# A change to a kernel

A Trainium2 kernel in Tile. Each change is traced through the code before it is run; then its result is given, and at the end why.

## The inputs

From the reference program:

~~~python
D_MODEL = 1024
BATCH = 1
SEQ = 512
DEPTH = 1
N_MEM = 256
GDN_HEADS = 8
GDN_DK = 128
GDN_DV = 128
GDN_KW = GDN_HEADS * GDN_DK
GDN_VW = GDN_HEADS * GDN_DV
SHORT_CONV = 4
CHUNK = 64
CONV_CH = D_MODEL
CONV_WIDTH = 31
XATTN_HEADS = 4
XATTN_HD = D_MODEL // XATTN_HEADS
D_FF = 2816
QKV_W = 2 * GDN_KW + GDN_VW
IN_SIZES = (QKV_W, GDN_VW, GDN_HEADS, GDN_HEADS, 2 * CONV_CH, 2 * D_MODEL)
IN_WIDTH = QKV_W + GDN_VW + 2 * GDN_HEADS + 2 * CONV_CH + 2 * D_MODEL
DN_ALPHA = (2 * DEPTH) ** 0.25
DN_BETA = (8 * DEPTH) ** -0.25
LN_EPS = 1e-5
RMS_EPS = 1e-6
_first_inputs = first_inputs
_narrow_inputs = first_inputs
HEAD_DIM = 64
RET_HEADS = 8
NSA_HEADS = 8
NSA_KV_HEADS = 2
NSA_GROUP = NSA_HEADS // NSA_KV_HEADS
D_RET = RET_HEADS * HEAD_DIM
D_NSA = NSA_HEADS * HEAD_DIM
D_MIX = D_RET + D_NSA
D_KV = NSA_KV_HEADS * HEAD_DIM
N_BRANCH = 3
RET_CHUNK = 128
ROPE_THETA = 10000.0
CMP_BLOCK = 32
CMP_STRIDE = 16
CMP_HIDDEN = 256
SLC_BLOCK = 64
SLC_TOPK = 16
EPS = 1e-6
def setup_inputs(seed=0):
    out = dict(first_inputs(seed))
    for name, value in second_inputs(seed + 1).items():
        if name != "x":
            out[name + "_2"] = value
    for name, value in third_inputs(seed + 2).items():
        if name != "x":
            out[name + "_3"] = value
    return out
def setup_inputs(seed=0):
    import zlib
    import numpy as np
    out = dict(_drawn_inputs(seed))
    spreads = {}
    factors = {'b_gate_3': 8.0}
    for name, (base, spread) in spreads.items():
        noise = np.random.default_rng([zlib.crc32(name.encode()), seed]).standard_normal(out[name].shape)
        drawn = base * np.exp(spread * noise) if base else spread * noise
        out[name] = __import__('jax').numpy.asarray(drawn.astype(out[name].dtype))
    for name, factor in factors.items():
        out[name] = (out[name] * factor).astype(out[name].dtype)
    return out
~~~

## The kernel

This version passes the check below. Parts that the changes do not touch are left out, as marked.

~~~python
import math
from contextlib import ExitStack
import numpy as np
import concourse.bass as bass
import concourse.tile as tile
from concourse import mybir
from concourse._compat import with_exitstack
FT = mybir.dt.float32
FR = mybir.dt.float32r
AF = mybir.ActivationFunctionType
OP = mybir.AluOpType
AX = mybir.AxisListType
PSUM = bass.MemoryType.PSUM
DRAM = bass.MemoryType.DRAM
T = 512
D = 1024
FF = 2816
ALPHA = 2.0 ** 0.25
# ... lines 19 to 24 stand in the diff
    j = np.arange(128)[None, :]
    m = np.zeros((12, 128, 128), f32)
    m[0] = p == j
    m[1] = p <= j
# ... lines 29 to 44 left out
    rope = np.concatenate([c, c, -s, s], 1).reshape(4, 128, 128).transpose(1, 0, 2)
# ... lines 46 to 49 left out
    cr, sr, cc, sc = (np.asarray(v, f32) for v in (np.cos(ar), np.sin(ar), np.cos(ac), np.sin(ac)))
# ... lines 51 to 61 left out
    cneg = np.where(valid > 0, 0.0, NEG).astype(f32)
# ... lines 63 to 72 left out
class Act:
    def __init__(self, make, per=2):
        self.make, self.per, self.tiles = make, per, {}
    def pair(self, i):
        if i not in self.tiles:
            self.tiles[i] = (self.make(), self.make())
        return self.tiles[i]
    def hi(self, k):
        return self.pair(k // self.per)[0][:, k % self.per]
# ... lines 82 to 88 stand in the diff
    def nm(x):
# ... lines 90 to 115 stand in the diff
        PE.matmul(o, lhsT, rhs, start=start, stop=stop)
    def mm3(o, lh, rh, start, stop):
        pe_ns[0] += 650.0
        PE.matmul(o, lh[1], rh[0], start=start, stop=False)
        PE.matmul(o, lh[0], rh[1], start=False, stop=False)
        PE.matmul(o, lh[0], rh[0], start=False, stop=stop)
    def run(*gens):
        for g in gens:
            for _ in g:
                pass
    def seq(*gens):
        for g in gens:
            yield from g
    def interleave(*weighted):
        live = [[g, w, 0.0] for g, w in weighted]
        while live:
            it = min(live, key=lambda e: e[2] / e[1])
            before = pe_ns[0]
            try:
                next(it[0])
            except StopIteration:
                live.remove(it)
# ... lines 138 to 147 stand in the diff
    def columns(rows):
        r = t1()
        V.memset(r, 0.0)
        at = 0
        for key, src in rows:
            n, w = src.shape
# ... lines 154 to 158 left out
        c = cpool.tile([128, 128], FT, name=nm("cols"))
        A.copy(c, p[:, :128])
        for key, src in rows:
# ... lines 162 to 167 left out
        S.dma_start(t, bass.AP(tensor=ap.tensor, offset=ap.offset, ap=[[0, 128], [1, n]]))
        return t
    def wide_row(name):
        t = slot(FT, (128, D))
        ap = a[name]
        S.dma_start(t, bass.AP(tensor=ap.tensor, offset=ap.offset, ap=[[0, 128], [1, D]]))
        return t
# ... lines 175 to 193 stand in the diff
        for kk in range(2):
            p = tbank()
            for j in range(4):
                PE.transpose(p[:, j], x[:, (4 * kk + j) * 128:(4 * kk + j + 1) * 128], ident)
# ... lines 198 to 201 left out
    def inv_sqrt(o, x, scale, eps, n):
        V.tensor_scalar(o, x, scale, eps, OP.mult, OP.add)
        G.tensor_tensor(o, o, nhalf[:, :n], OP.pow)
    def layer_norm_rows(y, g, b):
        st = tiny((128, 2, 6))
        for i in range(2):
            V.bn_stats(st[:, i], y[:, i * 512:(i + 1) * 512])
        mv = tiny((128, 2))
        V.bn_aggr(mv, st)
        r = tiny((128, 1))
# ... lines 212 to 222 stand in the diff
                h, l = wload(src, k0, kn, c0 + f * 128, n * 128)
                for i in range(n):
                    for k in range(kn):
                        cs = slice(i * 128, (i + 1) * 128)
                        mm3(ps[i], (h[:, k, cs], l[:, k, cs]), (act.hi(k0 + k), act.lo(k0 + k)),
                            k0 + k == 0, k0 + k == nk - 1)
                yield
            for i in range(n):
                consume(f + i, ps[i])
            f += n
            yield
    def token_proj(src, c0, cn, act, nk, consume, tail=0):
        ps = [bank() for _ in range(4)]
        per = max(1, min(nk, 1024 // cn))
        chunks = [(k0, min(per, nk - k0)) for k0 in range(0, nk, per)]
        held = []
# ... lines 239 to 244 left out
        for i, (k0, kn) in enumerate(chunks):
# ... lines 246 to 249 left out
            for tt in range(4):
                part(tt, k0, kn, h, l)
            yield
        for tt in range(4):
            for w in held:
# ... lines 255 to 261 stand in the diff
            y = slot(FT, (128, D))
            S.dma_start(y, rows[tt])
            ys.append(y)
        return ys
# ... lines 266 to 272 stand in the diff
        def first(tt, p):
            V.scalar_tensor_tensor(ys[tt][:, :512], ys[tt][:, :512], alpha, p, OP.mult, OP.add)
        def second(tt, p):
            y = ys[tt]
            V.scalar_tensor_tensor(y[:, 512:], y[:, 512:], alpha, p, OP.mult, OP.add)
            if norm is not None:
# ... lines 279 to 289 left out
        yield from token_proj(src, 0, 512, act, nk, first)
        yield from token_proj(src, 512, 512, act, nk, second, tail=3)
    def rms_rows(y):
        junk = slot(FT, (128, D))
        ss = tiny((128, 1))
        A.activation(junk, y, AF.Square, accum_out=ss)
# ... lines 296 to 302 stand in the diff
            ps = []
            for w, c0 in ((wg, gc), (wu, uc)):
                pp = [bank(), bank()]
                ps.append(pp)
                for kh in range(2):
                    hi, lo = wload(w, 4 * kh, 4, c0 + fp * 128, 256)
# ... lines 309 to 314 left out
            for f in range(2):
                sg = t2()
                A.activation(sg, ps[0][f], AF.Silu)
                V.scalar_tensor_tensor(sg, sg, scale, ps[1][f], OP.mult, OP.mult)
                split(sg, h.hi(fp + f), h.lo(fp + f), G)
# ... lines 320 to 326 stand in the diff
        def part(c0):
            def consume(tt, p):
                y = ys[tt][:, c0:c0 + 512]
                V.scalar_tensor_tensor(y, y, ALPHA, p, OP.mult, OP.add)
# ... lines 331 to 341 stand in the diff
            y = slot(FT, (128, D))
            S.dma_start(y, xr[tt * 128:(tt + 1) * 128])
            to_act(y, act, tt)
            x_dram.setdefault("x", []).append(xr[tt * 128:(tt + 1) * 128])
            yield
    KC = {}
    def setup_columns():
# ... lines 349 to 365 left out
        c = cpool.tile([128, 4], FT, name="c4")
        A.copy(c, p[:, :4])
        for i, key in enumerate(("qn2", "ksn", "kwn", "kcn2")):
            cols[key] = c[:, i:i + 1]
        yield
    def tap31(j, c):
# ... lines 372 to 382 stand in the diff
                h, l = wload(w, 0, 8, base + c * 128, 128)
                for k in range(8):
# ... lines 385 to 404 stand in the diff
                p = tbank()
                for j in range(4):
                    c = 4 * kk + j
                    PE.transpose(p[:, j], cv["out"][c // 2][:, c % 2, tt * 128:(tt + 1) * 128], ident)
                A.copy(y[:, kk * 512:(kk + 1) * 512].rearrange("p (j d) -> p j d", j=4), p)
# ... lines 410 to 428 left out
    gd = {}
    def gdn_gates():
        w = dram_w("w_in")
        act = acts["b1_1"]
        dtb, alog = bcast_row("gdn_dt_bias", 8), bcast_row("gdn_a_log", 8)
        h, l = wload(w, 0, 8, 4096, 16)
# ... lines 435 to 441 stand in the diff
            PE.transpose(pt[:, tt, :16], ab[:16, tt * 128:(tt + 1) * 128], ident[:16, :16])
        small = cpool.tile([128, 12, 32], FT, name="gsmall")
        def sm(i):
            return small[:, i].rearrange("p (c h) -> p c h", c=4)
        A.activation(sm(0), pt[:, :, 8:16], AF.Sigmoid)
        V.tensor_tensor(sm(1), pt[:, :, 0:8], dtb[:, None, :].to_broadcast([128, 4, 8]), OP.add)
# ... lines 448 to 472 left out
        A.activation(small[:, 8], small[:, 8], AF.Exp)
        A.activation(small[:, 9], pc[:, 32:64], AF.Exp)
        gd.update(beta=sm(0), gc=sm(5), egc=sm(6), negc=sm(7), kd=sm(8), egl=sm(9))
# ... lines 476 to 493 stand in the diff
            A.activation(x, p, AF.Copy, scale=tap(3))
# ... lines 495 to 556 stand in the diff
            G.tensor_tensor(C, mt, b4(lev[i]), OP.mult)
# ... lines 558 to 575 stand in the diff
                yield
# ... lines 577 to 585 stand in the diff
                A.activation(o[:, c], p[:, 1], AF.Copy, scale=gd["egc"][:, c, h:h + 1])
# ... lines 587 to 598 stand in the diff
            if c < 3:
                Sn = t1()
                if c:
                    V.scalar_tensor_tensor(Sn, Sx, gd["egl"][:, c, h:h + 1], p[:, 1], OP.mult, OP.add)
# ... lines 603 to 610 left out
        s_ = t2((128, 4, 128))
        A.activation(s_, o, AF.Square)
        r = tiny((128, 4))
# ... lines 614 to 619 stand in the diff
            mm3(pz, (hw[:, k], lw[:, k]), (act.hi(k), act.lo(k)), k == 0, k == 7)
# ... lines 621 to 672 stand in the diff
    def mem_kv():
        w = dram_w("w_xkv")
        mem = a["mem"].rearrange("o t d -> (o t) d")
        act = Act(lambda: slot(FR, (128, 4, 256)), 4)
        for tt in range(2):
            y = slot(FT, (128, D))
# ... lines 679 to 697 left out
        for hf in range(2):
            ps = [bank(), bank()]
# ... lines 700 to 711 left out
    def soft(ps, P_, gate=None):
        m = tiny((128, 1))
        V.reduce_max(m, ps, axis=AX.X, negate=True)
        s_ = tiny((128, 1))
        A.activation(P_, ps, AF.Exp, bias=m, scale=1.0, accum_out=s_)
# ... lines 717 to 721 left out
    def cross_attention():
# ... lines 723 to 727 left out
        def consume(f, p):
# ... lines 729 to 731 left out
        def head(h):
            po = [bank(), bank()]
            for tt in range(4):
# ... lines 735 to 738 left out
                P_ = t2()
# ... lines 740 to 756 left out
    n2 = {}
    W2 = {"rq": 0, "rk": 512, "rv": 1024, "rg": 1536, "nq": 2048, "ng": 2560, "ck": 3072, "cv": 3200, "sk": 3328,
          "gl": 3840}
    def head_rms(p, nh):
        s_ = t2((128, 8, 64))
# ... lines 762 to 766 left out
    def nsa_keys():
# ... lines 768 to 771 left out
        def consume(tt, p):
# ... lines 773 to 786 left out
    def nsa_queries():
        w = dram_w("w_in_2")
        act = acts["b1_4"]
        n2["q"] = [slot(FT) for _ in range(2)]
        def consume(tt, p):
            pv = p.rearrange("p (h d) -> p h d", h=8)
            r = head_rms(pv, 8)
            q = t2((128, 8, 64))
            V.tensor_tensor(q, pv, r[:, :, None].to_broadcast([128, 8, 64]), OP.mult)
            V.tensor_scalar(q, q, 0.125, None, OP.mult)
            pt = tbank()
            for j in range(4):
                PE.transpose(pt[:, j], q[:, 2 * j:2 * j + 2].rearrange("p u d -> p (u d)"), ident)
            for j in range(2):
                A.activation(n2["q"][j][:, :, tt * 128:(tt + 1) * 128], pt[:, 2 * j:2 * j + 2], AF.Copy,
                             scale=cols["qn2"])
        yield from token_proj(w, W2["nq"], 512, act, 8, consume)
    def nsa_gates():
        w = dram_w("w_in_2")
        act = acts["b1_4"]
        h, l = wload(w, 0, 8, W2["gl"], 24)
        p = bank()
        for k in range(8):
            mm3(p[:24], (h[:, k], l[:, k]), (act.hi(k), act.lo(k)), k == 0, k == 7)
        s_ = t2()
        A.activation(s_[:24], p[:24], AF.Sigmoid, bias=cols["bg2"][:24])
        pt = tbank()
        for tt in range(4):
            PE.transpose(pt[:, tt, :24], s_[:24, tt * 128:(tt + 1) * 128], ident[:24, :24])
        g = cpool.tile([128, 4, 24], FT, name="nsag")
        A.copy(g, pt[:, :, :24])
        n2["gate"] = g
        yield
    def compress():
# ... lines 821 to 824 left out
        raw = []
        def consume(f, p):
# ... lines 827 to 831 left out
        for i, nmx in enumerate(("k", "v")):
# ... lines 833 to 843 left out
            for g in range(2):
                p = bank()
                mm(p, dup[:, g], raw[i])
                for par in range(2):
                    ps_ = slice(par * 64, (par + 1) * 64)
                    src = p[ps_, par:par + 1]
# ... lines 850 to 875 left out
            if nmx == "k":
                s_ = t2()
# ... lines 878 to 890 left out
            else:
                vc = cpool.tile([64, 64], FT, name="vc")
                A.copy(vc, p[:64, :64])
                n2["vc"] = vc
            yield
        cm = slot(FT, (128, 2, 4, 2, 64))
        S.dma_start(cm, a["k_cmp"])
# ... lines 898 to 904 stand in the diff
            nk = (tt + 1) * 128
            for hp in range(2):
                h = 2 * j + hp
                hs = slice(hp * 64, (hp + 1) * 64)
                p = tbank((128, T))
                mm(p[:, :64], q[hs, ts_], n2["kc"][hs])
                P_ = t1()
# ... lines 912 to 914 left out
                s_ = tiny((128, 1))
# ... lines 916 to 926 left out
                for b in range(2):
# ... lines 928 to 930 left out
                    P_ = t2()
# ... lines 932 to 943 left out
        V.tensor_mul(u, po, n2["ng"][j // 2][:, j % 2])
        split(u, n2["act"].hi(4 + j), n2["act"].lo(4 + j))
        yield
    def ret_qk(key, c0):
        w = dram_w("w_in_2")
        act = acts["b1_4"]
        n2[key] = [slot(FT) for _ in range(2)]
        def consume(tt, p):
            pv = p.rearrange("p (h u d) -> p h u d", h=8, u=2)
            o, s_ = t2((128, 8, 2, 32)), t2((128, 8, 2, 32))
# ... lines 954 to 966 left out
    def ret_v():
        w = dram_w("w_in_2")
        n2["rv"] = [slot(FT) for _ in range(2)]
        def consume(tt, p):
            A.copy(n2["rv"][tt // 2][:, tt % 2], p)
        yield from token_proj(w, W2["rv"], 512, acts["b1_4"], 8, consume)
    def silu_proj(key, c0):
        w = dram_w("w_in_2")
        tiles = []
        n2[key] = tiles
        def consume(f, p):
            if f % 2 == 0:
                tiles.append(slot(FT))
# ... lines 980 to 986 stand in the diff
            hs = slice(hp * 64, (hp + 1) * 64)
            dec = t2()
            S.dma_start(dec, a["k_decay"][h])
            for st in range(4):
                n = T - st * 128
                p = tbank((128, T))
                mm(p[:, :n], k[hs, st * 128:(st + 1) * 128], q[hs, st * 128:])
                at = t2()
# ... lines 995 to 997 left out
        of = t2()
# ... lines 999 to 1004 left out
        on = t2((128, 8, 64))
# ... lines 1006 to 1015 left out
    n3 = {}
    def na_qk(key, c0, scale):
        tiles = []
        n3[key] = tiles
        def consume(f, p):
            if f % 2 == 0:
                tiles.append(slot(FT))
            A.activation(tiles[f // 2][:, f % 2], p, AF.Copy, scale=scale)
        yield from feature_proj(dram_w("w_in_3"), c0, 4, acts["b2"], 8, consume)
    def na_v():
        n3["v"] = [slot(FT) for _ in range(2)]
        def consume(tt, p):
            A.copy(n3["v"][tt // 2][:, tt % 2], p)
        yield from token_proj(dram_w("w_in_3"), 1024, 512, acts["b2"], 8, consume)
    def rpb_tables():
        scr = dpool.tile([120, 64, 128], FT, name="rpbscr")
        z = t1()
        V.memset(z, 0.0)
        S.dma_start(z[:120, 48:79], a["na_rpb_3"].rearrange("o h r c -> (o h r) c"))
        S.dma_start(scr, z[:120, None, :].to_broadcast([120, 64, 128]))
        win = cpool.tile([128, 64], FT, name="win")
# ... lines 1037 to 1043 stand in the diff
            hs = slice(hp * 64, (hp + 1) * 64)
            tab = slot(FT, (128, 14, 64))
            scr = n3["scr"]
            for hf in range(2):
                src = scr[h * 15:h * 15 + 1, 0:1, 0:1]
                S.dma_start(tab[hf * 64:(hf + 1) * 64],
# ... lines 1050 to 1052 left out
            for tt in range(4):
# ... lines 1054 to 1056 left out
                P_ = t2()
# ... lines 1058 to 1060 left out
                s_ = tiny((128, 1))
# ... lines 1062 to 1076 left out
    def mla_latents():
# ... lines 1078 to 1083 left out
        def consume(tt, p):
            ts_ = slice(tt * 128, (tt + 1) * 128)
            s_ = t2()
# ... lines 1087 to 1106 left out
    def rope32(o, x, tt, nh):
# ... lines 1108 to 1110 left out
        s_ = t2((128, 8, 2, 2, 8))
# ... lines 1112 to 1117 left out
    def mla_up():
# ... lines 1119 to 1128 left out
        for tt in range(4):
# ... lines 1130 to 1155 left out
            G.tensor_copy(kr[:, :, 64:], n3["kpe"][:, tt][:, None, :].to_broadcast([128, 8, 32]))
            for i in range(2):
                p = tbank()
                for j in range(4):
                    PE.transpose(p[:96, j], kr[:, 4 * i + j], ident)
                for j in range(2):
# ... lines 1162 to 1168 stand in the diff
            q, k = n3["mq"][j][:96, hp], n3["mk"][j][:96, hp]
            for tt in range(4):
                ts_ = slice(tt * 128, (tt + 1) * 128)
                p = tbank((128, T))
                mm(p, q[:, ts_], k)
                P_ = t2()
                soft(p, P_)
                yield
                p = tbank()
                for kt in range(4):
                    PE.transpose(p[:, kt], P_[:, kt * 128:(kt + 1) * 128], ident)
                pt = t2((128, 4, 128))
                A.copy(pt, p)
                for kt in range(4):
                    mm(po[hs, ts_], n3["mv"][kt // 2][:, kt % 2, h], pt[:, kt], kt == 0, kt == 3)
# ... lines 1184 to 1245 stand in the diff
    "w_mix_out", "ln2_g", "ln2_b", "w_xq", "w_xkv", "w_xo", "ln3_g", "ln3_b", "ffn2_wg", "ffn2_wu", "ffn2_wd", "ln4_g",
    "ln4_b", "norm_w_2", "w_in_2", "ret_norm_w_2", "q_norm_w_2", "k_norm_cmp_2", "k_norm_slc_2", "k_norm_win_2",
    "cmp_pos_k_2", "cmp_w1_k_2", "cmp_w2_k_2", "cmp_pos_v_2", "cmp_w1_v_2", "cmp_w2_v_2", "b_gate_2", "w_out_2",
    "w_in_3", "b_gate_3", "na_rpb_3", "mla_q_norm_3", "mla_w_uq_3", "mla_kv_norm_3", "mla_w_ukv_3", "w_branch_na_3",
    "w_branch_mla_3", "w_out_3", "ln1_g_3", "ln1_b_3", "w_ffn_in_3", "w_ffn_out_3", "ln2_g_3", "ln2_b_3",
# ... lines 1251 to 1266 left out
~~~

## The check

Each version is built for the chip and then run in the instruction-level simulator with its race detector on. The run must end, and the outputs must be finite and agree with the reference within bounds. A version can fail by a data race, a semaphore race, a deadlock, NaN or inf, wrong values, a read of memory that it has not written, or a refusal by the build. The simulator fills memory that was never written with NaN and refuses most reads of bytes that still belong to an earlier tile. Tile gives a tile its slot at its first write; tiles of one tag take their slots in the order in which the code first writes them, while other ready work may be reordered; a deadlock over slots is found when the kernel is built.

## Change 1, to the kernel above

~~~diff
--- before.py
+++ after.py
@@ -19,6 +19,8 @@
 LN_EPS = 1e-5
 RMS_EPS = 1e-6
 NEG = -1e30
+MARKS = None
+CONV_LATER = 0
 def shape_constants():
     f32 = np.float32
     p = np.arange(128)[:, None]
@@ -82,7 +84,7 @@
     def lo(self, k):
         return self.pair(k // self.per)[1][:, k % self.per]
 @with_exitstack
-def kernel_body(ctx: ExitStack, tc: tile.TileContext, a: dict, out: bass.AP, upto=99, manual=False):
+def kernel_body(ctx: ExitStack, tc: tile.TileContext, a: dict, out: bass.AP, upto=99):
     nc = tc.nc
     V, A, G, PE, S = nc.vector, nc.scalar, nc.gpsimd, nc.tensor, nc.sync
     n_names = [0]
@@ -90,26 +92,45 @@
         n_names[0] += 1
         return f"{x}{n_names[0]}"
     cpool = ctx.enter_context(tc.tile_pool(name="cpool", bufs=1))
-    spool = ctx.enter_context(tc.tile_pool(name="spool", bufs=30))
-    wpool = ctx.enter_context(tc.tile_pool(name="wpool", bufs=3))
-    tpool = ctx.enter_context(tc.tile_pool(name="tpool", bufs=10))
+    xpool = ctx.enter_context(tc.tile_pool(name="xpool", bufs=8))
     ypool = ctx.enter_context(tc.tile_pool(name="ypool", bufs=10))
-    psum = ctx.enter_context(tc.tile_pool(name="psum", bufs=5, space=PSUM))
     dpool = ctx.enter_context(tc.tile_pool(name="dpool", bufs=1, space=DRAM))
-    if manual:
-        ctx.enter_context(tc.manual_schedule())
-    def slot(dt=FR, shape=(128, 2, T)):
-        return spool.tile(list(shape), dt, tag="s", name=nm("s"))
+    now = {}
+    class phase:
+        def __init__(self, banks, work, lo=None):
+            self.banks, self.work, self.lo = banks, work, lo or V
+        def __enter__(self):
+            self.stack = ExitStack()
+            self.ps = self.stack.enter_context(tc.tile_pool(name=nm("ps"), bufs=1, space=PSUM, reuse_waits="tile"))
+            self.sb = self.stack.enter_context(tc.tile_pool(name=nm("sb"), bufs=1, reuse_waits="tile"))
+            self.before = dict(now)
+            now["ps"] = self.ps
+            now["lo"] = self.lo
+            now.update({("ps", t): self.ps for t in self.banks})
+            now.update({("psn", t): n for t, n in self.banks.items()})
+            now.update({("sb", t): (self.sb, n) for t, n in self.work.items()})
+            return self
+        def __exit__(self, *e):
+            self.stack.close()
+            now.clear()
+            now.update(self.before)
+    def work(tag, shape, dt=FT):
+        pool, n = now["sb", tag]
+        return pool.tile(list(shape), dt, tag=tag, name=nm(tag), bufs=n)
+    def slot(dt=FR, shape=(128, 2, T), tag="m"):
+        return work(tag, shape, dt)
+    def xslot():
+        return xpool.tile([128, 2, T], FR, tag="x", name=nm("x"))
     def t2(shape=(128, T), dt=FT):
-        return tpool.tile(list(shape), dt, tag="t2", name=nm("t2"))
+        return work("t2", shape, dt)
     def t1(shape=(128, 128), dt=FT):
         return ypool.tile(list(shape), dt, tag="t1", name=nm("t1"))
     def tiny(shape):
-        return ypool.tile(list(shape), FT, tag="tiny", name=nm("tiny"), bufs=16)
-    def bank(shape=(128, T)):
-        return psum.tile(list(shape), FT, tag="mm", name=nm("mm"), bufs=5)
+        return ypool.tile(list(shape), FT, tag="tiny", name=nm("tiny"), bufs=24)
+    def bank(shape=(128, T), tag="pj"):
+        return now["ps", tag].tile(list(shape), FT, tag=tag, name=nm("mm"), bufs=now["psn", tag])
     def tbank(shape=(128, 4, 128)):
-        return psum.tile(list(shape), FT, tag="tp", name=nm("tp"), bufs=3)
+        return bank(shape, "tp")
     pe_ns = [0.0]
     def mm(o, lhsT, rhs, start=True, stop=True):
         pe_ns[0] += 300.0
@@ -138,10 +159,8 @@
                 continue
             it[2] += pe_ns[0] - before + 50.0
             yield
-    sq = cpool.tile([128, 12, 128], FT, name="sq")
-    S.dma_start(sq, a["k_squares"])
-    ident, triu, gneg, cneg, ones = sq[:, 0], sq[:, 1], sq[:, 2], sq[:, 3], sq[:, 11]
-    lev = [sq[:, 4 + i] for i in range(7)]
+    ident = cpool.tile([128, 128], FT, name="ident")
+    S.dma_start(ident, a["k_squares"][:, 0])
     nhalf = cpool.tile([128, 8], FT, name="nhalf")
     V.memset(nhalf, -0.5)
     cols = {}
@@ -175,19 +194,16 @@
     def dram_w(name):
         ap = a[name]
         return ap.rearrange("o r c -> (o r) c") if len(ap.shape) == 3 else ap
-    def wload(src, k0, kn, c0, cn):
-        n = kn * cn
-        raw = wpool.tile([128, 1024], FT, tag="wr", name=nm("wr"), bufs=4)
-        hi = wpool.tile([128, 1024], FR, tag="wh", name=nm("wh"), bufs=4)
-        lo = wpool.tile([128, 1024], FR, tag="wl", name=nm("wl"), bufs=4)
-        rv, hv, lv = (t[:, :n].rearrange("p (k c) -> p k c", k=kn) for t in (raw, hi, lo))
-        S.dma_start(rv, src[k0 * 128:(k0 + kn) * 128, c0:c0 + cn].rearrange("(k p) c -> p k c", p=128))
-        A.copy(hi[:, :n], raw[:, :n])
-        V.tensor_sub(lo[:, :n], raw[:, :n], hi[:, :n].bitcast(FT))
-        return hv, lv
     def split(src, hi, lo, eng=None):
         A.copy(hi, src)
         (eng or V).tensor_sub(lo, src, hi.bitcast(FT))
+    def wload(src, k0, kn, c0, cn):
+        n = kn * cn
+        raw, hi, lo = work("wr", (128, 1024)), work("wh", (128, 1024), FR), work("wl", (128, 1024), FR)
+        rv, hv, lv = (t[:, :n].rearrange("p (k c) -> p k c", k=kn) for t in (raw, hi, lo))
+        S.dma_start(rv, src[k0 * 128:(k0 + kn) * 128, c0:c0 + cn].rearrange("(k p) c -> p k c", p=128))
+        split(raw[:, :n], hi[:, :n], lo[:, :n], now["lo"])
+        return hv, lv
     def new_act():
         return Act(slot)
     def to_act(x, act, tt):
@@ -212,11 +228,11 @@
         inv_sqrt(r, mv[:, 1:2], 1.0, LN_EPS, 1)
         V.scalar_tensor_tensor(y, y, mv[:, 0:1], g, OP.subtract, OP.mult)
         V.scalar_tensor_tensor(y, y, r, b, OP.mult, OP.add)
-    def feature_proj(src, c0, nf, act, nk, consume):
+    def feature_proj(src, c0, nf, act, nk, consume, tag="pj"):
         f = 0
         while f < nf:
             n = min(2, nf - f)
-            ps = [bank() for _ in range(n)]
+            ps = [bank(tag=tag) for _ in range(n)]
             step = 8 // n if nk > 8 // n else nk
             for k0 in range(0, nk, step):
                 kn = min(step, nk - k0)
@@ -255,7 +271,7 @@
                 part(tt, *w)
             consume(tt, ps[tt])
             yield
-    x_dram = {}
+    x_dram, acts = {}, {}
     def residual(rows):
         ys = []
         for tt in range(4):
@@ -266,7 +282,7 @@
     def block_out(act, nk, src, ys, alpha, norm, key, dest=None):
         if norm is not None:
             g, b = wide_row(norm[0]), wide_row(norm[1])
-        new = new_act()
+        new = Act(xslot)
         acts[key] = new
         if key == "b1_4":
             nw = wide_row("norm_w_2")
@@ -296,7 +312,6 @@
         r = tiny((128, 1))
         inv_sqrt(r, ss, 1.0 / D, RMS_EPS, 1)
         return r
-    acts = {}
     def swiglu(act, wg, gc, wu, uc, scale, h, f0, f1):
         wg, wu = dram_w(wg), dram_w(wu)
         for fp in range(f0, f1, 2):
@@ -320,7 +335,7 @@
             yield
     def ffn(act, wg, gc, wu, uc, wd, scale, res, norm, key, dest=None):
         cut = 12
-        h = new_act()
+        h = Act(lambda: slot(tag="h"))
         yield from swiglu(act, wg, gc, wu, uc, scale, h, 0, cut)
         ys = residual(res)
         src = dram_w(wd)
@@ -331,11 +346,11 @@
             return consume
         for c0 in (0, 512):
             yield from token_proj(src, c0, 512, h, cut, part(c0))
-        h2 = new_act()
+        h2 = Act(lambda: slot(tag="h"))
         yield from swiglu(act, wg, gc + cut * 128, wu, uc + cut * 128, scale, h2, 0, 22 - cut)
         yield from block_out(h2, 22 - cut, src[cut * 128:], ys, 1.0, norm, key, dest)
     def load_x():
-        act = new_act()
+        act = Act(xslot)
         acts["x"] = act
         xr = a["x"].rearrange("o t d -> (o t) d")
         for tt in range(4):
@@ -372,11 +387,12 @@
         i = j * 8 + c
         return cols[f"taps{i // 124}"][:, i % 124:i % 124 + 1]
     cv = {}
-    def glu_conv():
+    def glu_conv(c0, c1):
         w = dram_w("w_in")
         act = acts["b1_1"]
-        cv["out"] = [slot(FT) for _ in range(4)]
-        for c in range(8):
+        for c in range(c0, c1):
+            if c % 2 == 0:
+                cv.setdefault("out", []).append(slot(FT, tag="ma"))
             ps = []
             for base in (4112, 4112 + 1024):
                 p = bank()
@@ -385,20 +401,21 @@
                     mm3(p, (h[:, k], l[:, k]), (act.hi(k), act.lo(k)), k == 0, k == 7)
                 ps.append(p)
                 yield
-            pad = slot(FT, (128, T + 30))
+            pad = work("pad", (128, T + 30))
             V.memset(pad[:, :30], 0.0)
-            sg = t2()
+            sg = work("sg", (128, T))
             A.activation(sg, ps[1], AF.Sigmoid)
             V.tensor_mul(pad[:, 30:], sg, ps[0])
             o = cv["out"][c // 2][:, c % 2]
-            V.tensor_scalar(o, pad[:, 0:T], tap31(0, c), cols["convb"][:, c:c + 1], OP.mult, OP.add)
-            for j in range(1, 31):
-                V.scalar_tensor_tensor(o, pad[:, j:j + T], tap31(j, c), o, OP.mult, OP.add)
+            with tc.high_priority(-CONV_LATER):
+                V.tensor_scalar(o, pad[:, 0:T], tap31(0, c), cols["convb"][:, c:c + 1], OP.mult, OP.add)
+                for j in range(1, 31):
+                    V.scalar_tensor_tensor(o, pad[:, j:j + T], tap31(j, c), o, OP.mult, OP.add)
             yield
     def conv_norm():
         ys = []
         for tt in range(4):
-            y = slot(FT, (128, D))
+            y = slot(FT, (128, D), "ma")
             st = tiny((128, 2, 6))
             ps = []
             for kk in range(2):
@@ -435,7 +452,7 @@
         p = bank()
         for k in range(8):
             mm3(p[:16], (h[:, k], l[:, k]), (act.hi(k), act.lo(k)), k == 0, k == 7)
-        ab = t2()
+        ab = work("sg", (128, T))
         A.copy(ab[:16], p[:16])
         pt = tbank()
         for tt in range(4):
@@ -476,18 +493,18 @@
         yield
     def four(x, h):
         return x[:, :, h:h + 1].to_broadcast([128, 4, 128])
-    def gdn_head(h):
+    def gdn_rows(h):
         w = dram_w("w_in")
         act = acts["b1_1"]
-        qkv = []
-        for i in range(3):
+        kq = slot(FT, (128, 4, 2, 128), "kq")
+        vk = slot(FT, (128, 2, 4, 128), "vk")
+        v, kdec = vk[:, 0], vk[:, 1]
+        for i in (1, 0, 2):
             hw, lw = wload(w, 0, 8, i * 1024 + h * 128, 128)
             p = bank()
             for k in range(8):
                 mm3(p, (hw[:, k], lw[:, k]), (act.hi(k), act.lo(k)), k == 0, k == 7)
-                if k == 3:
-                    yield
-            x = t2()
+            x = work("xr", (128, T))
             def tap(j):
                 c = j * 24 + i * 8 + h
                 return cols["q4"][:, c:c + 1]
@@ -495,62 +512,56 @@
             for d in range(1, 4):
                 V.scalar_tensor_tensor(x[:, d:], p[:, :T - d], tap(3 - d), x[:, d:], OP.mult, OP.add)
             A.activation(x, x, AF.Silu)
-            qkv.append(x)
-            yield
-        rows = []
-        for i in range(3):
+            yield
             p = tbank()
             for c in range(4):
-                PE.transpose(p[:, c], qkv[i][:, c * 128:(c + 1) * 128], ident)
+                PE.transpose(p[:, c], x[:, c * 128:(c + 1) * 128], ident)
             if i == 2:
-                vk = slot(FT, (128, 2, 4, 128))
-                v, kdec = vk[:, 0], vk[:, 1]
                 A.copy(v, p)
-                rows.append(v)
                 break
-            s_ = t2((128, 4, 128))
+            s_ = work("sq", (128, 4, 128))
             A.activation(s_, p, AF.Square)
             r = tiny((128, 4))
             V.reduce_sum(r, s_, axis=AX.X)
+            inv_sqrt(r, r, 1.0, RMS_EPS, 4)
             if i == 0:
-                inv_sqrt(r, r, 1.0, RMS_EPS, 4)
                 V.tensor_scalar(r, r, 128 ** -0.5, None, OP.mult)
-            else:
-                inv_sqrt(r, r, 1.0, RMS_EPS, 4)
             V.tensor_tensor(s_, p, r[:, :, None].to_broadcast([128, 4, 128]), OP.mult)
-            rows.append(s_)
-            yield
-        qn, kn, v = rows
-        kq = slot(FT, (128, 4, 2, 128))
-        for i, src in ((0, kn), (1, qn)):
+            yield
             p = tbank()
             for c in range(4):
-                PE.transpose(p[:, c], src[:, c], ident)
-            A.copy(kq[:, :, i], p)
-        G.tensor_tensor(kdec, kn, four(gd["kd"], h), OP.mult)
+                PE.transpose(p[:, c], s_[:, c], ident)
+            A.copy(kq[:, :, 1 - i], p)
+            if i == 1:
+                G.tensor_tensor(kdec, s_, four(gd["kd"], h), OP.mult)
+            yield
+        gd["rows", h] = kq, v, kdec
         yield
-        p = tbank()
+    def gdn_head(h):
+        while ("rows", h) not in gd:
+            yield
+        kq, v, kdec = gd["rows", h]
+        p = bank(tag="gt", shape=(128, 4, 128))
         dt_ = t2((128, 4, 128))
         for c in range(4):
             PE.transpose(p[:, c], gd["gc"][:, c, h:h + 1].to_broadcast([128, 128]), ident)
         for c in range(4):
             V.scalar_tensor_tensor(dt_[:, c], p[:, c], gd["gc"][:, c, h:h + 1], gneg, OP.subtract, OP.add)
         A.activation(dt_, dt_, AF.Exp)
-        ma = slot(FT, (128, 2, 4, 128))
-        mt, at = ma[:, 0], ma[:, 1]
+        mc, yx = slot(FT, (128, 2, 4, 128), "mc"), slot(FT, (128, 2, 4, 128), "yx")
+        at = work("at", (128, 4, 128))
+        mt, C, Y, X = mc[:, 0], mc[:, 1], yx[:, 0], yx[:, 1]
         for cc in range(2):
-            p = tbank((128, 2, 2, 128))
+            p = bank(tag="gt", shape=(128, 2, 2, 128))
             for c in range(2):
                 ch = 2 * cc + c
                 mm(p[:, c], kq[:, ch, 0], kq[:, ch])
-            V.tensor_tensor(at[:, 2 * cc:2 * cc + 2], p[:, :, 1], dt_[:, 2 * cc:2 * cc + 2], OP.mult)
             for c in range(2):
                 ch = 2 * cc + c
                 V.scalar_tensor_tensor(mt[:, ch], p[:, c, 0], gd["beta"][:, ch, h:h + 1], dt_[:, ch],
                                        OP.mult, OP.mult)
+            V.tensor_tensor(at[:, 2 * cc:2 * cc + 2], p[:, :, 1], dt_[:, 2 * cc:2 * cc + 2], OP.mult)
         yield
-        yx, pc_ = slot(FT, (128, 2, 4, 128)), slot(FT, (128, 2, 4, 128))
-        Y, X, P_, C = yx[:, 0], yx[:, 1], pc_[:, 0], pc_[:, 1]
         def b4(m):
             return m[:, None, :].to_broadcast([128, 4, 128])
         for i in range(7):
@@ -558,18 +569,18 @@
             if i == 0:
                 V.tensor_tensor(Y, b4(ident), C, OP.subtract)
             else:
-                p = tbank()
+                p = bank(tag="gt", shape=(128, 4, 128))
                 for c in range(4):
                     mm(p[:, c], C[:, c], X[:, c])
-                A.copy(P_, p)
-                yield
-                p = tbank()
+                A.copy(X, p)
+                yield
+                p = bank(tag="gt", shape=(128, 4, 128))
                 for c in range(4):
-                    mm(p[:, c], P_[:, c], Y[:, c])
+                    mm(p[:, c], X[:, c], Y[:, c])
                 V.tensor_tensor(Y, Y, p, OP.subtract)
             yield
             if i < 6:
-                p = tbank()
+                p = bank(tag="gt", shape=(128, 4, 128))
                 for c in range(4):
                     PE.transpose(p[:, c], Y[:, c], ident)
                 A.copy(X, p)
@@ -577,9 +588,9 @@
         o = t2((128, 4, 128))
         Sx = None
         for c in range(4):
-            p = tbank()
             r = t1()
             if c:
+                p = bank(tag="gt", shape=(128, 4, 128))
                 mm(p[:, 0], kq[:, c, 0], Sx)
                 mm(p[:, 1], kq[:, c, 1], Sx)
                 V.scalar_tensor_tensor(r, p[:, 0], gd["negc"][:, c, h:h + 1], v[:, c], OP.mult, OP.add)
@@ -587,12 +598,12 @@
             else:
                 r = v[:, 0]
             yield
-            p = tbank()
+            p = bank(tag="gt", shape=(128, 4, 128))
             mm(p[:, 0], Y[:, c], r)
             vn = t1()
             V.tensor_scalar(vn, p[:, 0], gd["beta"][:, c, h:h + 1], None, OP.mult)
             yield
-            p = tbank()
+            p = bank(tag="gt", shape=(128, 4, 128))
             if c < 3:
                 mm(p[:, 1], kdec[:, c], vn)
             mm(p[:, 0], at[:, c], vn)
@@ -614,6 +625,8 @@
         V.reduce_sum(r, s_, axis=AX.X)
         inv_sqrt(r, r, 1.0 / 128, RMS_EPS, 4)
         G.tensor_tensor(o, o, r[:, :, None].to_broadcast([128, 4, 128]), OP.mult)
+        w = dram_w("w_in")
+        act = acts["b1_1"]
         hw, lw = wload(w, 0, 8, 3072 + h * 128, 128)
         pz = bank()
         for k in range(8):
@@ -621,52 +634,50 @@
         z = t2()
         A.activation(z, pz, AF.Silu)
         yield
-        p = tbank()
+        p = bank(tag="gt", shape=(128, 4, 128))
         for c in range(4):
             PE.transpose(p[:, c], o[:, c], ident)
-        if h % 2 == 0:
-            gd[f"o{h // 2}"] = slot(FT)
-        V.scalar_tensor_tensor(gd[f"o{h // 2}"][:, h % 2], p.rearrange("p a b -> p (a b)"), cols["gng"], z,
+        if h // 2 not in gd:
+            gd[h // 2] = slot(FT, tag="ma")
+        V.scalar_tensor_tensor(gd[h // 2][:, h % 2], p.rearrange("p a b -> p (a b)"), cols["gng"], z,
                                OP.mult, OP.mult)
         yield
-    def gate_proj(key, wname, c0, act, bias):
+    def gate_proj(key, wname, c0, act, bias, tag="m", bt="pj"):
         w = dram_w(wname)
         tiles = []
         gd[key] = tiles
         def consume(f, p):
             if f % 2 == 0:
-                tiles.append(slot(FT))
+                tiles.append(slot(FT, tag=tag))
             b = 0.0 if bias is None else bias[:, f:f + 1]
             A.activation(tiles[f // 2][:, f % 2], p, AF.Sigmoid, bias=b)
-        yield from feature_proj(w, c0, 8, act, 8, consume)
+        yield from feature_proj(w, c0, 8, act, 8, consume, bt)
     def split_o():
         act = new_act()
         gd["oact"] = act
         for f in range(8):
-            split(gd[f"o{f // 2}"][:, f % 2], act.hi(f), act.lo(f))
+            split(gd[f // 2][:, f % 2], act.hi(f), act.lo(f))
             if f % 2:
                 yield
-    def merge(ykey, ka, kb, wa, acta, wb, actb, nk, bias):
-        wa, wb = dram_w(wa), dram_w(wb)
-        act = new_act()
+    def gated(key, w, act, nk, bias):
+        w = dram_w(w)
+        for f in range(8):
+            p = bank()
+            h, l = wload(w, 0, nk, f * 128, 128)
+            for k in range(nk):
+                mm3(p, (h[:, k], l[:, k]), (act.hi(k), act.lo(k)), k == 0, k == nk - 1)
+            u = gd[key][f // 2][:, f % 2]
+            if bias is None:
+                V.tensor_mul(u, u, p)
+            else:
+                V.scalar_tensor_tensor(u, p, bias[:, f:f + 1], u, OP.add, OP.mult)
+            yield f
+    def merge(ykey, ka, kb, wb, actb, nk, bias, tag):
+        act = Act(lambda: slot(tag=tag))
         acts[ykey] = act
-        for f in range(8):
-            ps = []
-            for w, src in ((wa, acta), (wb, actb)):
-                p = bank()
-                h, l = wload(w, 0, nk, f * 128, 128)
-                for k in range(nk):
-                    mm3(p, (h[:, k], l[:, k]), (src.hi(k), src.lo(k)), k == 0, k == nk - 1)
-                ps.append(p)
-                yield
+        for f in gated(kb, wb, actb, nk, bias):
             u = t2()
-            V.tensor_mul(u, gd[ka][f // 2][:, f % 2], ps[0])
-            t = t2()
-            if bias is None:
-                V.tensor_mul(t, gd[kb][f // 2][:, f % 2], ps[1])
-            else:
-                V.scalar_tensor_tensor(t, ps[1], bias[:, f:f + 1], gd[kb][f // 2][:, f % 2], OP.add, OP.mult)
-            G.tensor_tensor(u, u, t, OP.add)
+            G.tensor_tensor(u, gd[ka][f // 2][:, f % 2], gd[kb][f // 2][:, f % 2], OP.add)
             split(u, act.hi(f), act.lo(f))
             yield
     xa = {}
@@ -898,7 +909,7 @@
         n2["cm"] = cm
     def nsa_pair(j):
         g = j // 2
-        po = bank()
+        po = bank(tag="po")
         q = n2["q"][j // 2][:, j % 2]
         for tt in range(4):
             ts_ = slice(tt * 128, (tt + 1) * 128)
@@ -980,7 +991,7 @@
             A.activation(tiles[f // 2][:, f % 2], p, AF.Silu)
         yield from feature_proj(w, c0, 4, acts["b1_4"], 8, consume)
     def ret_pair(j):
-        po = bank()
+        po = bank(tag="po")
         q, k = n2["rq"][j // 2][:, j % 2], n2["rk"][j // 2][:, j % 2]
         for hp in range(2):
             h = 2 * j + hp
@@ -1037,7 +1048,7 @@
         S.dma_start(win, a["k_win"])
         n3["scr"], n3["win"] = scr, win
     def na_pair(j):
-        po = bank()
+        po = bank(tag="po")
         q, k = n3["q"][j // 2][:, j % 2], n3["k"][j // 2][:, j % 2]
         for hp in range(2):
             h = 2 * j + hp
@@ -1162,7 +1173,7 @@
                     A.copy(n3["mk"][2 * i + j][:96, :, ts_], p[:96, 2 * j:2 * j + 2])
             yield
     def mla_pair(j):
-        po = bank()
+        po = bank(tag="po")
         for hp in range(2):
             h = 2 * j + hp
             hs = slice(hp * 64, (hp + 1) * 64)
@@ -1184,62 +1195,121 @@
                 yield
         split(po, n3["ml"].hi(j), n3["ml"].lo(j))
         yield
-    run(setup_columns())
-    run(load_x())
-    run(ffn(acts["x"], "ffn1_wg", 0, "ffn1_wu", 0, "ffn1_wd", 0.5, x_dram["x"], ("ln1_g", "ln1_b"), "b1_1",
-            out if upto == 1 else None))
+    def mark(label):
+        if MARKS is not None:
+            MARKS.append((label, n_names[0]))
+    def mark(label):
+        if MARKS is not None:
+            MARKS.append((label, n_names[0]))
+    def w_tags(n):
+        return {"wr": n, "wh": n, "wl": n}
+    FFN_PHASE = ({"pj": 5, "tp": 3}, {"h": 12, "m": 7, "t2": 4, **w_tags(5)})
+    mark("ffn1")
+    with phase(*FFN_PHASE):
+        run(load_x())
+        first = ffn(acts["x"], "ffn1_wg", 0, "ffn1_wu", 0, "ffn1_wd", 0.5, x_dram["x"], ("ln1_g", "ln1_b"), "b1_1",
+                    out if upto == 1 else None)
+        for _ in range(4):
+            next(first)
+        run(setup_columns())
+        sq = cpool.tile([128, 11, 128], FT, name="sq")
+        S.dma_start(sq, a["k_squares"][:, 1:])
+        triu, gneg, cneg, ones = sq[:, 0], sq[:, 1], sq[:, 2], sq[:, 10]
+        lev = [sq[:, 3 + i] for i in range(7)]
+        run(first)
     if upto == 1:
         return
-    run(gdn_gates())
-    heads = [seq(gdn_head(0), gdn_head(2), gdn_head(4), gdn_head(6)),
-             seq(gdn_head(1), gdn_head(3), gdn_head(5), gdn_head(7))]
-    run(interleave((glu_conv(), 1.0), (interleave((heads[0], 1.0), (heads[1], 1.0)), 1.0)))
-    run(interleave((gate_proj("ga", "w_in", 6160, acts["b1_1"], None), 1.0), (conv_norm(), 0.3)))
-    run(gate_proj("gcx", "w_in", 7184, acts["b1_1"], None))
-    run(split_o())
-    run(merge("y1", "ga", "gcx", "w_gdn_out", gd["oact"], "w_conv_out", cv["act"], 8, cols["bco"]))
-    run(block_out(acts["y1"], 8, dram_w("w_mix_out"), residual(x_dram["b1_1"]), ALPHA, ("ln2_g", "ln2_b"), "b1_2",
-                  dest=out if upto == 2 else None))
+    with ExitStack() as outer:
+        outer.enter_context(phase({}, {"ma": 12}))
+        mark("gdn")
+        with phase({"pj": 3, "tp": 2, "gt": 3},
+                   {"kq": 3, "vk": 3, "mc": 2, "yx": 2, "at": 2, "pad": 2, "sg": 1, "xr": 3, "sq": 2, "t2": 5,
+                    **w_tags(3)}, G):
+            run(gdn_gates())
+            run(gdn_rows(0), glu_conv(0, 1), gdn_rows(1), glu_conv(1, 2))
+            proj = seq(*[g for h in range(2, 8) for g in (gdn_rows(h), glu_conv(h, h + 1))],
+                       gate_proj("ga", "w_in", 6160, acts["b1_1"], None, "ma"))
+            chains = interleave((seq(*[gdn_head(h) for h in (0, 2, 4, 6)]), 1.0),
+                                (seq(*[gdn_head(h) for h in (1, 3, 5, 7)]), 1.0))
+            run(interleave((proj, 1.2), (chains, 1.0)))
+        mark("mix2")
+        with phase({"pj": 5, "tp": 3}, {"m": 12, "t2": 5, **w_tags(4)}):
+            run(gate_proj("gcx", "w_in", 7184, acts["b1_1"], None))
+            run(split_o())
+            run(gated("ga", "w_gdn_out", gd["oact"], 8, None))
+            run(conv_norm())
+            run(merge("y1", "ga", "gcx", "w_conv_out", cv["act"], 8, cols["bco"], "ma"))
+            mark("mixout")
+            run(block_out(acts["y1"], 8, dram_w("w_mix_out"), residual(x_dram["b1_1"]), ALPHA, ("ln2_g", "ln2_b"), "b1_2",
+                          out if upto == 2 else None))
     if upto == 2:
         return
-    run(mem_kv())
-    run(cross_attention())
-    run(block_out(acts["xo"], 8, dram_w("w_xo"), residual(x_dram["b1_2"]), ALPHA, ("ln3_g", "ln3_b"), "b1_3",
-                  dest=out if upto == 3 else None))
+    mark("xa")
+    with phase({"pj": 5, "tp": 3}, {"m": 20, "t2": 8, **w_tags(4)}):
+        run(mem_kv())
+        run(cross_attention())
+        mark("xo")
+        run(block_out(acts["xo"], 8, dram_w("w_xo"), residual(x_dram["b1_2"]), ALPHA, ("ln3_g", "ln3_b"), "b1_3",
+                      out if upto == 3 else None))
     if upto == 3:
         return
-    run(ffn(acts["b1_3"], "ffn2_wg", 0, "ffn2_wu", 0, "ffn2_wd", 0.5, x_dram["b1_3"], ("ln4_g", "ln4_b"), "b1_4",
-            out if upto == 4 else None))
+    mark("ffn2")
+    with phase(*FFN_PHASE):
+        run(ffn(acts["b1_3"], "ffn2_wg", 0, "ffn2_wu", 0, "ffn2_wd", 0.5, x_dram["b1_3"], ("ln4_g", "ln4_b"), "b1_4",
+                out if upto == 4 else None))
     if upto == 4:
         return
-    rt = slot(FT, (128, 4, 128))
-    S.dma_start(rt, a["k_rope"])
-    n2["rope"] = rt
-    run(nsa_keys(), nsa_queries(), nsa_gates(), compress())
-    run(silu_proj("ng", W2["ng"]))
-    n2["act"] = new_act()
-    run(interleave((seq(*[nsa_pair(j) for j in range(4)]), 1.0),
-                   (seq(ret_qk("rq", W2["rq"]), ret_qk("rk", W2["rk"]), ret_v(), silu_proj("rg", W2["rg"])), 1.0)))
-    run(*[ret_pair(j) for j in range(4)])
-    run(block_out(n2["act"], 8, dram_w("w_out_2"), residual(x_dram["b1_4"]), 1.0, None, "b2", dest=out if upto == 5 else None))
+    mark("nsa1")
+    with ExitStack() as outer:
+        outer.enter_context(phase({}, {"m": 26, **w_tags(3)}))
+        with phase({"pj": 5, "tp": 3}, {"t2": 8}):
+            rt = slot(FT, (128, 4, 128))
+            S.dma_start(rt, a["k_rope"])
+            n2["rope"] = rt
+            run(ret_qk("rq", W2["rq"]), ret_qk("rk", W2["rk"]), ret_v())
+            run(nsa_keys(), nsa_queries(), nsa_gates(), compress())
+        mark("nsa2")
+        n2["act"] = new_act()
+        with phase({"pj": 2, "po": 2, "tp": 4}, {"t2": 8}):
+            run(silu_proj("ng", W2["ng"]))
+            run(silu_proj("rg", W2["rg"]))
+            run(interleave((seq(*[nsa_pair(j) for j in range(4)]), 1.0),
+                           (seq(*[ret_pair(j) for j in range(4)]), 0.4)))
+        mark("out2")
+        with phase({"pj": 5, "tp": 3}, {"t2": 8}):
+            run(block_out(n2["act"], 8, dram_w("w_out_2"), residual(x_dram["b1_4"]), 1.0, None, "b2",
+                          out if upto == 5 else None))
     if upto == 5:
         return
-    rpb_tables()
-    run(na_qk("q", 0, 0.125), na_qk("k", 512, 1.0), na_v())
-    n3["na"] = new_act()
-    run(interleave((seq(*[na_pair(j) for j in range(4)]), 1.0),
-                   (seq(mla_latents(), gate_proj("g3a", "w_in_3", 1952, acts["b2"], cols["bg3"][:, 0:8])), 1.0)))
-    run(mla_up())
-    n3["ml"] = new_act()
-    run(interleave((seq(*[mla_pair(j) for j in range(4)]), 1.0),
-                   (gate_proj("g3b", "w_in_3", 2976, acts["b2"], cols["bg3"][:, 8:16]), 1.0)))
-    run(merge("y3", "g3a", "g3b", "w_branch_na_3", n3["na"], "w_branch_mla_3", n3["ml"], 4, None))
-    run(block_out(acts["y3"], 8, dram_w("w_out_3"), residual(x_dram["b2"]), ALPHA, ("ln1_g_3", "ln1_b_3"), "b3_1",
-                  dest=out if upto == 6 else None))
+    mark("na1")
+    with ExitStack() as outer:
+        outer.enter_context(phase({}, {"m": 26, "t2": 8, **w_tags(3)}))
+        with phase({"pj": 5, "tp": 3}, {}):
+            rpb_tables()
+            run(na_qk("q", 0, 0.125), na_qk("k", 512, 1.0), na_v(), mla_latents())
+        mark("na2")
+        n3["na"] = new_act()
+        with phase({"pj": 2, "po": 1, "tp": 5}, {}):
+            run(interleave((seq(*[na_pair(j) for j in range(4)]), 1.0),
+                           (gate_proj("g3a", "w_in_3", 1952, acts["b2"], cols["bg3"][:, 0:8]), 1.0)))
+            mark("mla1")
+            run(mla_up())
+            mark("mla2")
+            n3["ml"] = new_act()
+            run(interleave((seq(*[mla_pair(j) for j in range(4)]), 1.0),
+                           (gate_proj("g3b", "w_in_3", 2976, acts["b2"], cols["bg3"][:, 8:16]), 1.0)))
+        mark("out3")
+        with phase({"pj": 5, "tp": 3}, {}):
+            run(gated("g3a", "w_branch_na_3", n3["na"], 4, None))
+            run(merge("y3", "g3a", "g3b", "w_branch_mla_3", n3["ml"], 4, None, "m"))
+            run(block_out(acts["y3"], 8, dram_w("w_out_3"), residual(x_dram["b2"]), ALPHA, ("ln1_g_3", "ln1_b_3"), "b3_1",
+                          out if upto == 6 else None))
     if upto == 6:
         return
-    run(ffn(acts["b3_1"], "w_ffn_in_3", 0, "w_ffn_in_3", FF, "w_ffn_out_3", 1.0, x_dram["b3_1"],
-            ("ln2_g_3", "ln2_b_3"), "b3_2", out))
+    mark("ffn3")
+    with phase(*FFN_PHASE):
+        run(ffn(acts["b3_1"], "w_ffn_in_3", 0, "w_ffn_in_3", FF, "w_ffn_out_3", 1.0, x_dram["b3_1"],
+                ("ln2_g_3", "ln2_b_3"), "b3_2", out))
 _INS = [
     "x", "mem", "ffn1_wg", "ffn1_wu", "ffn1_wd", "ln1_g", "ln1_b", "w_in", "gdn_conv_qkv", "gdn_a_log", "gdn_dt_bias",
     "gdn_norm_g", "w_gdn_out", "conv_dw_w", "conv_dw_b", "conv_ln_g", "conv_ln_b", "w_conv_out", "b_conv_out",
~~~

### Trace

1. Hunks in order.
 - `MARKS` and `CONV_LATER = 0` are added.
 - Global pools become `xpool` (8), `ypool`, and per-phase SBUF/PSUM pools. `slot` uses tag "m" by default and `tiny` has 24 bufs.
 - `sq` loses its identity plane. `wload` takes its subtract engine from `now["lo"]`.
 - `block_out` and `load_x` use `Act(xslot)`. `ffn` uses tag "h".
 - `glu_conv` takes a range, with tags "ma", "pad", "sg".
 - `gdn_head` splits into `gdn_rows` and `gdn_head`, with tags kq, vk, mc, yx, at, and PSUM tag "gt". `P_` is folded into X.
 - `merge` becomes `gated` plus `merge`. The pair functions take `bank(tag="po")`.
 - The driver opens phases.

2. PSUM. FFN has 5+3, gdn 3+2+3, nsa2 2+2+4, na2 2+1+5: eight one-bank tiles each (512 fp32 = 2 KiB). Outer phases pass `{}` for banks. Every "po" user runs inside a phase that lists "po", so no tag is missing.

3. `sq` indices. The DMA reads `a["k_squares"][:, 1:]`, 11 planes. triu 1→0, gneg 2→1, cneg 3→2, lev 4+i→3+i, ones 11→10. All shift by one. They are bound before `gdn_gates` runs.

4. GPSIMD with PSUM? `now["lo"]` is G in the gdn phase, but `split(raw..., hi..., lo..., now["lo"])` touches SBUF only. `to_act` and others that split PSUM keep V by default. `G.tensor_tensor(kdec, s_, ...)` reads `s_`, an SBUF tile. Legal.

5. Folding `P_` into X. Does a read of old X survive? `mm(p[:, c], C[:, c], X[:, c])` reads X, then `A.copy(X, p)` depends on p, then `mm(p[:, c], X[:, c], Y[:, c])`, and the next `A.copy(X, p)` stores Y transposed. For i=0 X is written by the transpose before i=1 reads it. At i=6 no further X is read. Values are unchanged.
 `kq[:, :, 1 - i]`: k (i=1) to 0, q (i=0) to 1, as before. The q scale still follows `inv_sqrt`.

6. Chunk c=0: `p` moves under `if c:`; the else branch uses only `v[:, 0]`. In the last part `p[:, 1]` is read only for c<3, where it was written.

7. gdn slots, kq/vk at 3. Rows 0 and 1 precede the chains; row 2 takes the third slot. Row 3's `A.copy(kq...)` must wait for head 0. Its waiting copies can hold both "tp" banks. Does head 0 need "tp"? It uses "gt" for its chain, and its last reads of kq, v and kdec are in the c loop, before the tail's `tiny`, `wload` and `bank()`. The loop uses t1, which the rows do not use, and "o" from t2, which the rows do not use either. So kq frees without anything queued behind row 3. Row 5 against head 2 behaves the same. No cycle is found here.

8. "ma" at 12: conv outputs 4, ga 4, head outputs 4. `split_o` frees 4 for `conv_norm`'s four y; `y1` needs 8, which cv["out"] and those four y give back. "m" in mix2: gcx 4, oact 8, then cv act 8 after `gated` has read oact. It fits.

9. `xpool` at 8: one Act is 4 pairs, two tiles each, 4096 B. x is last read by the second `swiglu`, before b1_1 is written. b1_1 is last read by gcx, b1_4 by rg, b2 by g3b, each before its successor is written. This closes.

10. Space. FFN: 12+7+15 tiles of 4096 plus 4×2048 is 147456, plus 32768 and about 6.6 KB. gdn: 157952 plus the same, about 197 KB. na phases: 159744 plus the same, about 199 KB. Usable is about 212992, by the Trainium skill's SBUF page. `cpool` is partly in left-out lines, so the sum cannot be completed; nothing printed exceeds it.

11. FFN "m" at 7. First ffn: `load_x` uses four y, freed by `to_act`. Then `residual` takes 4 and `g, b` 2: six live. Sufficient.

12. Second ffn, key "b1_4". `residual`: `y = slot(FT, (128, D))` four times, "m" 4. `block_out`: g and b, 6. `nw = wide_row("norm_w_2")`, and `wide_row` does `t = slot(FT, (128, D))`: 7. All seven are filled by DMA before any normalising. Is there an eighth? `rms_rows` has `junk = slot(FT, (128, D))`, default tag "m". It scales by `1.0 / D`, and the RMS weight over D is `nw`. Its call site lies in left-out lines; `second`'s left-out body is where `nw` and a full row y meet, since `second` is `block_out`'s normalising consumer.

13. Can junk for tt=0 get a slot? y0 is needed after the RMS scale. y1 to y3 wait for their own `second`. nw is needed by all four. g and b are last read by `layer_norm_rows` for tt=3. Could the layer norms for tt=1..3 run ahead and release g and b? Each begins with `st = tiny((128, 2, 6))`. In code order `ss = tiny((128, 1))` of tt=0 comes first, and it is first written by `A.activation(junk, y, AF.Square, accum_out=ss)`, the instruction that lacks its slot. Tiles of one tag are first written in code order, so st for tt=1 must wait for ss. The cycle is: junk waits for g, b; these wait for the layer norm of tt=1..3; its st waits for ss; ss waits for junk. The 24 tiny bufs do not help, because order, not count, blocks. The old 30-slot "s" pool had room for junk.

14. Remaining phases. xa has "m" 20: no nw. out2 has norm None. ffn3 needs 4+2, six of 7. na and nsa hold 26. Their left-out bodies cannot be counted fully.

15. Weighing. Arithmetic, indices and engine rules hold in the changed code. The fault met is the slot cycle in ffn2: eight live "m" tiles against seven, with the tiny order shutting the escape. If `rms_rows` is called per row tile in `second`, it is certain on every schedule and is found when the kernel is built. The doubt is only the left-out call site. Tight SBUF in gdn and na is the lesser risk. The forecast is a deadlock over slots.

Verdict before the run: it deadlocks (chance of passing: 24 in 100).

### Result

The version deadlocked.

~~~text
DeadlockException: Deadlock detected!
Tile m2036_11938 (needed by I-11940, InstActivation from kernel.py::311) is waiting for a slot of tag 'm' of pool 'sb1722' (bufs=7); all of that tag's slots are held by m1843_10597, m1844_10599, m1845_10601, m1846_10603, m1991_11661, m1992_11663, m1993_11665.
If the tiles on a line above must be live at the same time, raise bufs= for their tag or give some of them another tag.
  line 1333, in kernel: with tile.TileContext(nc) as tc:
~~~

## Trying a fix

Steps 12 and 13 found it: m1843 to m1846 are the residual rows, m1991 to m1993 the rows `g`, `b` and `nw`, and m2036 is likely `junk`, refused by `sb1722` (bufs=7). A repair can supply an eighth "m" slot in `FFN_PHASE`.

~~~diff
--- before.py
+++ after.py
@@ -1204,5 +1204,5 @@
     def w_tags(n):
         return {"wr": n, "wh": n, "wl": n}
-    FFN_PHASE = ({"pj": 5, "tp": 3}, {"h": 12, "m": 7, "t2": 4, **w_tags(5)})
+    FFN_PHASE = ({"pj": 5, "tp": 3}, {"h": 12, "m": 8, "t2": 4, **w_tags(5)})
     mark("ffn1")
     with phase(*FFN_PHASE):
~~~

The eighth slot takes `junk`, whose only printed use is the Square, so it returns for the next row. The FFN phase grows from 147456 to 151552 bytes per partition, still below the gdn phase's 157952, so the largest total is unchanged. The risk is a second fault in the later nsa and na phases, where 26 "m" slots look nearly full and left-out lines hide some tiles. Chance of passing: 80 in 100.

The patched version passed the check.

The run confirms that one more "m" slot in `FFN_PHASE` cures the shortage; the patched version was not run on a chip. It adds no ordering and keeps the change whole, at the price of 4096 bytes per partition in each `ffn` phase. An eighth slot is not the only repair: as the message says, giving some of the tiles, such as `junk`, another tag could also serve. By the hunk header `+312`, line 311 is the Square in `rms_rows`, so m2036 is its output `junk`.

## Why change 1 failed

A set of tiles that must be live together needs at least as many slots as it has members, and, by the reading in step 13, the order rule for tiles of one tag, there "tiny", keeps later rows from running ahead to free one. The count comes from `"m": 7` in `FFN_PHASE`. Before the change the same lines drew on the shared tag "s" with bufs=30, which left room for the scratch row.

On a chip. The build stops while the instructions are being ordered, so no program exists and nothing reaches a chip.

The trace in hindsight. The forecast was right, by the true cause; steps 12 and 13 decided it, and their count of eight tiles against seven slots holds.

Recounted: eight PSUM tiles in each printed set; 147456, 157952 and 159744 bytes per phase; six live "m" tiles in the first and third `ffn`.

Step 12 left the call site of `rms_rows` in doubt. The message settles that it is reached, since its line 311 is the Square there. The release order in step 13 still leans on left-out lines, and the message names no "tiny" tile. Steps 8 and 10 lean on unseen bodies and `cpool` lines. The patched version passed, so neither the gdn slots nor the SBUF total stopped the check.

To carry over. When a large shared tag is split into small per-phase tags, count the live tiles for each caller of a shared helper, including tiles taken only under one key and scratch such as `junk`, against that tag's bufs.
